# A change to a kernel

A Trainium2 kernel in Tile. Each change is traced through the code before it is run; then its result is given, and at the end why.

## The inputs

From the reference program:

~~~python
D_MODEL = 1024
BATCH = 1
SEQ = 1024
DEPTH = 2
HEAD_DIM = 64
NORM_EPS = 1e-6
A_HEADS = 8
A_WIDTH = A_HEADS * HEAD_DIM
LORA_W = 64
LORA_A = 64
LNX_EPS = 64e-5
B_GROUPS = 8
B_GROUP_DIM = 64
B_WIDTH = B_GROUPS * B_GROUP_DIM
CHUNK = 128
GMLP_LN_EPS = 1e-5
EVEN_MIX = A_WIDTH + B_WIDTH
SHIFT_W = 3 * A_WIDTH + LORA_W + LORA_A
EVEN_IN = SHIFT_W + 2 * B_WIDTH + EVEN_MIX
C_HEADS = 16
C_KV_HEADS = 2
C_GROUP = C_HEADS // C_KV_HEADS
WINDOW = 128
ODD_MIX = C_HEADS * HEAD_DIM
KV_W = C_KV_HEADS * HEAD_DIM
ODD_IN = ODD_MIX + 2 * KV_W + ODD_MIX
N_EVEN = (DEPTH + 1) // 2
N_ODD = DEPTH // 2
kernel_name = "hybrid_rwkv7_gmlp_swa_adaln"
_drawn_inputs = setup_inputs
def setup_inputs(seed: int = 0) -> dict:
    key = jax.random.key(seed)
    ks = jax.random.split(key, 32)
    f32 = jnp.float32
    nrm = lambda k, shape, s: (jax.random.normal(k, shape, f32) * s).astype(f32)
    D = D_MODEL
    return {
        "x": nrm(ks[0], (BATCH, SEQ, D), 1.0),
        "c": nrm(ks[1], (BATCH, D), 1.0),
        "ada_w": nrm(ks[2], (DEPTH, D, 3 * D), 0.2 * D ** -0.5),
        "ada_b": nrm(ks[3], (DEPTH, 3 * D), 0.1),
        "norm_g": 1.0 + nrm(ks[4], (DEPTH, D), 0.02),
        "e_w_in": nrm(ks[5], (N_EVEN, D, EVEN_IN), D ** -0.5),
        "e_mu": jax.random.uniform(ks[6], (N_EVEN, SHIFT_W), f32),
        "e_w0": -0.5 + nrm(ks[7], (N_EVEN, A_WIDTH), 0.5),
        "e_w_up": nrm(ks[8], (N_EVEN, LORA_W, A_WIDTH), 0.5 * LORA_W ** -0.5),
        "e_a0": nrm(ks[9], (N_EVEN, A_WIDTH), 0.5),
        "e_a_up": nrm(ks[10], (N_EVEN, LORA_A, A_WIDTH), 0.5 * LORA_A ** -0.5),
        "e_k_k": 0.85 + nrm(ks[11], (N_EVEN, A_WIDTH), 0.05),
        "e_k_a": 1.0 + nrm(ks[12], (N_EVEN, A_WIDTH), 0.05),
        "e_r_k": nrm(ks[13], (N_EVEN, A_HEADS, HEAD_DIM), 0.1),
        "e_lnx_g": 1.0 + nrm(ks[14], (N_EVEN, A_WIDTH), 0.02),
        "e_lnx_b": nrm(ks[15], (N_EVEN, A_WIDTH), 0.02),
        "e_sg_ln_g": 1.0 + nrm(ks[16], (N_EVEN, B_WIDTH), 0.02),
        "e_sg_ln_b": nrm(ks[17], (N_EVEN, B_WIDTH), 0.02),
        "e_sg_w": nrm(ks[18], (N_EVEN, B_GROUPS, CHUNK, CHUNK), CHUNK ** -0.5),
        "e_sg_b": 1.0 + nrm(ks[19], (N_EVEN, B_GROUPS, CHUNK), 0.02),
        "e_w_out": nrm(ks[20], (N_EVEN, EVEN_MIX, D), EVEN_MIX ** -0.5),
        "o_w_in": nrm(ks[21], (N_ODD, D, ODD_IN), D ** -0.5),
        "o_sinks": nrm(ks[22], (N_ODD, C_HEADS), 0.5),
        "o_w_out": nrm(ks[23], (N_ODD, ODD_MIX, D), ODD_MIX ** -0.5),
        "final_g": 1.0 + nrm(ks[24], (D,), 0.02),
    }
def setup_inputs(seed=0):
    import zlib
    import numpy as np
    out = dict(_drawn_inputs(seed))
    spreads = {}
    factors = {'norm_g': 8.0,
     'e_w0': 28.672,
     'e_w_up': 64.0,
     'e_a0': 3.509,
     'e_a_up': 3.916,
     'e_k_k': 64.0,
     'e_k_a': 8.0,
     'e_r_k': 3.348,
     'e_lnx_g': 64.0,
     'e_lnx_b': 181.674,
     'e_sg_ln_g': 64.0,
     'e_sg_ln_b': 64.0,
     'e_sg_b': 64.0,
     'o_sinks': 200.0,
     'final_g': 22.121,
     'e_sg_w': 3.733,
     'o_w_in': 8.0,
     'o_w_out': 8.0}
    for name, (base, spread) in spreads.items():
        noise = np.random.default_rng([zlib.crc32(name.encode()), seed]).standard_normal(out[name].shape)
        drawn = base * np.exp(spread * noise) if base else spread * noise
        out[name] = __import__('jax').numpy.asarray(drawn.astype(out[name].dtype))
    for name, factor in factors.items():
        out[name] = (out[name] * factor).astype(out[name].dtype)
    return out
~~~

## The kernel

This version passes the check below. Parts that the changes do not touch are left out, as marked.

~~~python
import math
from contextlib import ExitStack
import numpy as np
import concourse.bacc as _bacc
import concourse.bass as bass
import concourse.tile as tile
from concourse import mybir
from concourse._compat import with_exitstack
F32 = mybir.dt.float32
F32R = mybir.dt.float32r
BF16 = mybir.dt.bfloat16
AF = mybir.ActivationFunctionType
# ... lines 13 to 16 left out
P = 128
# ... lines 18 to 39 left out
for _name, _w in (
    ("ident", 128), ("cblk", 128), ("oblk", 128), ("sel", 2), ("mr", 64), ("ma", 64),
    ("lt16", 128), ("m01", 2), ("bm", 2), ("tri", 128), ("alibi", 256),
# ... lines 43 to 49 left out
LAT = {"debt": 0.7, "share": 0.4, "p1": 2.31, "uw": 3.0, "mq": 4.0, "f0": 0.5, "sv0": 4.0, "wo": 2.31, "x1": 6.0, "yf": 7.85, "fetch": 3.85, "unit_norm": 12.0, "c81": 4.0, "qt1": 1.5, "bkt": 1.0, "qt2": 20.0, "qt3": 1.65, "qt4": 1.77, "qt5": 1.2, "qt6": 1.0, "yn": 12.0, "gm_tail1": 1.0, "gm_tail2": 12.0, "lnb": 1.0, "do_ada1": 5.25, "pick1": 0.5, "hop": 1.3, "ada": 8.0}
def _consts():
    c = np.zeros((P, NCON), np.float32)
    def put(name, a):
        c[:, CONSTS[name]:CONSTS[name] + a.shape[1]] = a
# ... lines 55 to 69 left out
    put("m01", np.stack([lane == 0, lane == 1], 1))
# ... lines 71 to 79 left out
def tile_kernel(ctx, tc, x, cons, par, rows, ada, ada0, ew, wup, sgw, sgb, ewo, ow, owo, out, dbg=None):
# ... lines 81 to 90 left out
    def cost(lhsT, rhs):
        n = math.prod(rhs.shape[1:])
        m = math.prod(lhsT.shape[1:])
# ... lines 94 to 99 left out
    def transpose(out, in_, ident):
        clock[0] += 512 / 2400.0
        return nc.tensor.transpose(out, in_, ident)
    V = nc.vector
# ... lines 104 to 106 left out
    wp = ctx.enter_context(tc.tile_pool(name="wp", bufs=2))
# ... lines 108 to 110 left out
    ps = pes.enter_context(tc.tile_pool(name="ps", bufs=2, space=PSUM, reuse_waits="tile"))
# ... lines 112 to 114 left out
        return ps.tile([P, HT], F32, name=name, tag="m", bufs=2)
    def pg(name):
        return ps.tile([P, HT], F32, name=name, tag="g", bufs=1)
    def psc(name):
        return ps.tile([P, HT], F32, name=name, tag="sc", bufs=1)
    def pM():
        return ps.tile([P, HT], F32, name="pM", tag="M", bufs=1)
# ... lines 122 to 137 left out
    V.tensor_scalar(out=ommu, in0=prm[:, COLS["mu"]:COLS["mu"] + 13], scalar1=-1.0, scalar2=1.0, op0=ALU.mult, op1=ALU.add)
    w0h = der[:, 13:17]
    V.tensor_scalar(out=w0h, in0=prm[:, COLS["w0"]:COLS["w0"] + 4], scalar1=0.5, scalar2=None, op0=ALU.mult)
    a0h = der[:, 17:21]
    V.tensor_scalar(out=a0h, in0=prm[:, COLS["a0"]:COLS["a0"] + 4], scalar1=0.5, scalar2=None, op0=ALU.mult)
    kah = der[:, 21:25]
    V.tensor_scalar(out=kah, in0=prm[:, COLS["ka"]:COLS["ka"] + 4], scalar1=0.5, scalar2=None, op0=ALU.mult)
    omka = der[:, 25:29]
    V.tensor_scalar(out=omka, in0=kah, scalar1=-1.0, scalar2=1.0, op0=ALU.mult, op1=ALU.add)
    rkh = der[:, 29:33]
    V.tensor_scalar(out=rkh, in0=prm[:, COLS["rk"]:COLS["rk"] + 4], scalar1=0.5, scalar2=None, op0=ALU.mult)
    lgh = der[:, 33:37]
    V.tensor_scalar(out=lgh, in0=prm[:, COLS["lg"]:COLS["lg"] + 4], scalar1=0.5, scalar2=None, op0=ALU.mult)
    lbh = der[:, 37:41]
    V.tensor_scalar(out=lbh, in0=prm[:, COLS["lb"]:COLS["lb"] + 4], scalar1=0.5, scalar2=None, op0=ALU.mult)
# ... lines 153 to 155 left out
    V.scalar_tensor_tensor(out=cth, in0=cth, scalar=1.0, in1=prm[:, 0:8], op0=ALU.add, op1=ALU.mult)
    V.tensor_scalar(out=cond, in0=cth, scalar1=0.5, scalar2=None, op0=ALU.mult)
# ... lines 158 to 166 left out
        V.tensor_tensor(out=dst, in0=pt[:, 0:nn], in1=prm[:, base:base + nn], op=ALU.add)
# ... lines 168 to 174 left out
        V.tensor_tensor(out=st[:, 2:3], in0=st[:, 0:1], in1=st[:, 1:2], op=ALU.add)
        V.tensor_scalar(out=st[:, 2:3], in0=st[:, 2:3], scalar1=1.0 / D, scalar2=NORM_EPS, op0=ALU.mult, op1=ALU.add)
        G.tensor_tensor(out=st[:, 3:4], in0=st[:, 2:3], in1=nhalf[:, 0:1], op=ALU.pow)
        return st[:, 3:4]
    def h_block(layer, xn, h, c0, pool, pf, bufs, tag):
        hi, lo = h[c0 // HT]
        sl = slice(c0 % HT, c0 % HT + P)
        for g in range(2):
            gs = slice(g * 4, g * 4 + 4)
# ... lines 184 to 194 left out
        raws = [wp.tile([P, 4, P], F32, name="wraw", tag="wraw", bufs=3) for g in range(2)]
# ... lines 196 to 200 left out
    def wsplit(raws, pace=True, E=G):
        hi = wp.tile([P, KC, P], F32R, name="whi", tag="whi", bufs=2)
        lo = wp.tile([P, KC, P], F32R, name="wlo", tag="wlo", bufs=2)
        for g in range(2):
            gs = slice(g * 4, g * 4 + 4)
# ... lines 206 to 241 left out
    BOOST = 1000000
# ... lines 243 to 253 left out
        V.scalar_tensor_tensor(out=dst[:, 1:HT], in0=pt[:, 0:HT - 1], scalar=PC("mu", n), in1=dst[:, 1:HT], op0=ALU.mult, op1=ALU.add)
# ... lines 255 to 259 left out
    def lora_evac(half, pt):
        sl = slice(half * HT, (half + 1) * HT)
# ... lines 262 to 275 left out
    with tc.tile_pool(name="st0", bufs=1, side="right", reuse_waits="tile") as sp, tc.manual_schedule(engines={nc.tensor.engine}):
# ... lines 277 to 295 left out
        def wpiece(i, g):
            gs = slice(g * 4, g * 4 + 4)
# ... lines 298 to 301 left out
        def ada_first(q):
# ... lines 303 to 317 left out
            ks2 = slice(2 * q, 2 * q + 2)
# ... lines 319 to 341 left out
        pts = [pproj("p0"), pproj("p1"), pM(), ps.tile([P, HT], F32, name="py", tag="y", bufs=1)]
# ... lines 343 to 392 left out
    gl = gls.enter_context(tc.tile_pool(name="gl", bufs=1, reuse_waits="tile"))
    res = ExitStack()
    u0 = res.enter_context(tc.tile_pool(name="u0", bufs=1, side="right", reuse_waits="tile"))
    rsol = res.enter_context(tc.tile_pool(name="rsol", bufs=1, side="right", reuse_waits="tile"))
    rcon = rsol.tile([P, NC1 - NC0], F32, name="rcon")
# ... lines 398 to 400 left out
    Z = rsol.tile([P, 8, P], F32, name="Z")
# ... lines 402 to 405 left out
    rows2 = (slice(0, 64), slice(64, 128))
    def utile(u, shape, name):
        return (u1 if u % 2 else u0).tile(shape, F32, name=name, tag=name, bufs=1)
    def tmp(nm, tag="t", bufs=5):
        return (lp if tag == "tp" else rt).tile([P, HT], F32, name=nm, tag=tag, bufs=bufs)
    def norm_scale(pt, sq, scale, eps, op0, op1, nm, pool):
        S.activation(sq, pt, AF.Square)
        st = pool.tile([P, 8], F32, name="ns" + nm, tag="ns" + nm, bufs=2)
        V.tensor_reduce(out=st, in_=sq.rearrange("p (a b) -> p a b", b=64), axis=AX.X, op=ALU.add)
        V.tensor_scalar(out=st, in0=st, scalar1=scale, scalar2=eps, op0=op0, op1=op1)
        iv = pool.tile([P, 8], F32, name="ni" + nm, tag="ni" + nm, bufs=2)
        G.tensor_tensor(out=iv, in0=st, in1=nhalf[:, 0:8], op=ALU.pow)
        V.tensor_tensor(out=sq.rearrange("p (a b) -> p a b", b=64), in0=pt.rearrange("p (a b) -> p a b", b=64), in1=iv.unsqueeze(2).to_broadcast([P, 8, 64]), op=ALU.mult)
    def front(un):
        j, half = un // 2, un % 2
        kS, rS, vS = ks.pop(un)
        ls = slice(half * HT, (half + 1) * HT)
        cj = slice(j * P, (j + 1) * P)
# ... lines 424 to 440 left out
        V.tensor_tensor(out=f, in0=kS, in1=f, op=ALU.mult)
# ... lines 442 to 447 left out
            transpose(pt[:, b * P:(b + 1) * P], kkn[:, b * P:(b + 1) * P], ident)
        sq = tmp("sqk")
        norm_scale(pt, sq, 1e-24, None, ALU.max, ALU.bypass, "k", rt)
        yield LAT["unit_norm"]
        pb = pm("kb")
        for b in range(4):
            transpose(pb[:, b * P:(b + 1) * P], sq[:, b * P:(b + 1) * P], ident)
        S.activation(kkn, pb, AF.Copy)
        kk8 = c8(kkn)
        f8 = c8(f)
        e28 = c8(E2)
        BK = rsol.tile([P, 8, P], F32, name="BK", tag="BK", bufs=1)
        V.tensor_tensor(out=BK[0:64, :, 64:128], in0=f8[0:64], in1=e28[0:64], op=ALU.mult)
        V.tensor_tensor(out=BK[64:128, :, 0:64], in0=f8[64:128], in1=e28[64:128], op=ALU.mult)
        V.scalar_tensor_tensor(out=tha, in0=tha, scalar=1.0, in1=E2, op0=ALU.add, op1=ALU.mult)
        aE8 = c8(tha)
        V.scalar_tensor_tensor(out=BK[0:64, :, 0:64], in0=kk8[0:64], scalar=0.5, in1=aE8[0:64], op0=ALU.mult, op1=ALU.mult)
        V.scalar_tensor_tensor(out=BK[64:128, :, 64:128], in0=kk8[64:128], scalar=0.5, in1=aE8[64:128], op0=ALU.mult, op1=ALU.mult)
        qb = tmp("qb")
        S.activation(qb, rS, AF.Copy, scale=rkh[:, j:j + 1])
        G.tensor_tensor(out=qb, in0=qb, in1=f, op=ALU.mult)
        qh = [rt.tile([P, HT], F32R, name="qh", tag="t", bufs=5) for n in range(2)]
        S.activation(qh[0], qb, AF.Copy)
        G.tensor_tensor(out=qh[1], in0=qb, in1=qh[0].bitcast(F32), op=ALU.subtract)
        pre[0] = un + 1
        yield lambda: scanned[0] >= un - 1
        AR = utile(un, [P, 2, 8, 64], "AR")
        e18 = c8(E1)
        V.scalar_tensor_tensor(out=AR[:, 0, :, 1:64], in0=kk8[:, :, 1:64], scalar=-1.0, in1=e18[:, :, 0:63], op0=ALU.mult, op1=ALU.mult)
        V.tensor_scalar(out=AR[:, 0, :, 0:1], in0=kk8[:, :, 0:1], scalar1=-1.0, scalar2=None, op0=ALU.mult)
        G.tensor_tensor(out=AR[:, 1, :, :], in0=c8(rS), in1=e18, op=ALU.mult)
        dC = lp.tile([P, 8], F32, name="dC", tag="dC", bufs=3)
        G.tensor_copy(dC.unsqueeze(2), e18[:, :, 63:64])
        us[un] = dict(AR=AR, BK=BK, dC=dC)
        solvable[0] = un + 1
        yield LAT["f0"]
        SV = utile(un, [P, 8, 2, 64], "SV")
        pv = pm("vn")
        for q in range(4):
            mm(pv[:, q * P:(q + 1) * P], lhsT=vS[:, q * P:(q + 1) * P], rhs=cblk, start=True, stop=True)
        pv4 = pv.rearrange("p (q e v) -> p q e v", q=4, e=2)
        S.activation(SV[64:128, 0:8:2, 0, :], pv4[0:64, :, 0, :], AF.Copy)
        S.activation(SV[64:128, 1:8:2, 0, :], pv4[64:128, :, 0, :], AF.Copy)
        S.activation(SV[0:64, 0:8:2, 1, :], pv4[0:64, :, 1, :], AF.Copy)
        S.activation(SV[0:64, 1:8:2, 1, :], pv4[64:128, :, 1, :], AF.Copy)
        yield LAT["c81"]
        BR = utile(un, [P, 8, 2, 2, 64], "BR")
        for g in range(2):
            pt = pm("bkt")
            for i in range(4):
                transpose(pt[:, i * P:(i + 1) * P], BK[:, g * 4 + i, :], ident)
            yield LAT["bkt"]
            S.activation(BR[:, g * 4:g * 4 + 4, :, 0, :], pt.rearrange("p (c e k) -> p c e k", c=4, e=2), AF.Copy)
        PA = utile(un, [P, 8, 2, 64], "PA")
        pt = pm("an")
        for i in range(4):
            transpose(pt[:, i * P:(i + 1) * P], AR[:, 0, 2 * i:2 * i + 2, :], ident)
        p4 = pt.rearrange("p (i e k) -> p i e k", i=4, e=2)
        for e in range(2):
            for cp in range(2):
                S.activation(PA[rows2[e], cp:8:2, 1, :], p4[rows2[cp], :, e, :], AF.Copy)
        us[un].update(SV=SV, BR=BR, PA=PA)
        scannable[0] = un + 1
        pq = pm("bon")
        for n in range(2):
            mm(pq, lhsT=oblr, rhs=qh[n], start=n == 0, stop=n == 1)
        yield lambda: posted[0] >= un - 1
        bv = lp.tile([P, HT], F32, name="bv", tag="bv", bufs=2)
        V.tensor_tensor(out=bv, in0=pq, in1=vS, op=ALU.mult)
        us[un].update(bv=bv)
    def solve(un):
        AR, BK = us[un]["AR"], us[un].pop("BK")
        yield LAT["sv0"]
# ... lines 521 to 531 stand in the diff
            cg = slice(g * 4, g * 4 + 4)
            pts = [pm("A"), pM()]
            for i in range(4):
                c = g * 4 + i
                for hd in range(2):
                    hs = rows2[hd]
                    mm(pts[hd][:, i * P:(i + 1) * P], lhsT=BK[hs, c, :], rhs=AR[hs, :, c, :], start=True, stop=True)
            for hd in range(2):
                os = rows2[1 - hd]
                p4 = pts[hd].rearrange("p (c t) -> p c t", t=P)
                V.tensor_tensor(out=BR[:, cg, hd, 1, :], in0=p4[:, :, 64:128], in1=mr4, op=ALU.mult)
                V.tensor_tensor(out=AV[os, cg, :], in0=p4[os, :, 0:64], in1=ma4[os], op=ALU.mult)
                b0 = hd * 64
                for qd in range(2):
                    rows = slice(b0 + qd * 32, b0 + qd * 32 + 32)
                    ac = qd * 32
                    S.activation(Dgv[rows, cg, :, :], p4[rows, :, ac:ac + 32].rearrange("p c (b t) -> p c b t", b=2), AF.Copy)
# ... lines 549 to 562 stand in the diff
            nc_ = i // 2 + 1
# ... lines 564 to 575 stand in the diff
        pt = pm("p1")
        for c in range(8):
            for e in range(2):
                mm(pt[rows2[e], c * 64:c * 64 + 64], lhsT=AV[rows2[1 - e], c, :], rhs=SV[rows2[1 - e], c, e, :], start=True, stop=True, tile_position=(64 - e * 64, e * 64))
# ... lines 580 to 599 stand in the diff
            rs = slice(qd * 32, qd * 32 + 32)
            zc = qd * 32
            if qd % 2:
                V.tensor_copy(Z[rs, :, zc:zc + 32], Zq[rs])
            else:
                S.activation(Z[rs, :, zc:zc + 32], Zq[rs], AF.Copy)
        yield LAT["qt4"]
        p1 = pM()
        p1v = p1.rearrange("p (c t) -> p c t", t=64)
        for c in range(8):
# ... lines 610 to 619 stand in the diff
                mm(p1v[a:a + 32, c, 32:64], lhsT=M1[b:b + 32, c, :], rhs=Zq[b:b + 32, c, :], start=True, stop=True, tile_position=(b, a))
        S.activation(Z[0:32, :, 32:64], p1v[0:32, :, 32:64], AF.Copy)
        S.activation(Z[64:96, :, 96:128], p1v[64:96, :, 32:64], AF.Copy)
        yield LAT["qt6"]
    def prep(un):
        u = us[un]
        AR, SV, BR, PA, dC = (u[k] for k in ("AR", "SV", "BR", "PA", "dC"))
        for g in range(2):
            cg = slice(g * 4, g * 4 + 4)
            pt = pm("uw")
            for i in range(4):
                mm(pt[:, i * P:(i + 1) * P], lhsT=Z[:, g * 4 + i, :], rhs=PA[:, g * 4 + i, :, :], start=True, stop=True)
            p4 = pt.rearrange("p (c a v) -> p c a v", c=4, a=2)
            S.activation(PA[:, cg, 1, :], p4[:, :, 1, :], AF.Copy)
            S.activation(SV[0:64, cg, 0, :], p4[0:64, :, 0, :], AF.Copy)
            S.activation(SV[64:128, cg, 1, :], p4[64:128, :, 0, :], AF.Copy)
        wdone[0] = un + 1
        yield LAT["uw"]
        for g in range(2):
            cg = slice(g * 4, g * 4 + 4)
            pt = pm("mq")
            for i in range(4):
                for e, hs in enumerate(rows2):
                    mm(pt[hs, i * P:(i + 1) * P], lhsT=PA[hs, g * 4 + i, 1, :], rhs=BR[hs, g * 4 + i, e, :, :], start=True, stop=True)
            p4 = pt.rearrange("p (c a v) -> p c a v", c=4, a=2)
            V.tensor_tensor(out=AR[:, 0, cg, :], in0=p4[:, :, 0, :], in1=i2.unsqueeze(1).to_broadcast([P, 4, 64]), op=ALU.add)
            V.tensor_tensor(out=AR[:, 1, cg, :], in0=p4[:, :, 1, :], in1=AR[:, 1, cg, :], op=ALU.add)
        pn = pm("pn")
        for c in range(8):
            for e, hs in enumerate(rows2):
                mm(pn[hs, c * 64:c * 64 + 64], lhsT=BR[:, c, e, 0, :], rhs=SV[:, c, e, :], start=True, stop=True)
        V.tensor_tensor(out=PA[:, :, 0, :], in0=pn.rearrange("p (c v) -> p c v", c=8), in1=dC.unsqueeze(2).to_broadcast([P, 8, 64]), op=ALU.mult)
        yield LAT["mq"]
    def scan(un):
        half, u = un % 2, us[un]
        AR, SV, BR, PA, dC = (u[k] for k in ("AR", "SV", "BR", "PA", "dC"))
        if half:
            V.tensor_copy(PA[:, 0, 1, :], Sst)
        else:
            V.tensor_copy(PA[:, 1, 1, :], PA[:, 0, 0, :])
        yield LAT["hop"]
        pc = psc("chain")
        for c in range(1 - half, 8 - half):
            yc = slice(c * 64, c * 64 + 64)
            for hs in rows2:
                mm(pc[hs, yc], lhsT=AR[hs, 0, c, :], rhs=PA[hs, c, 1, :], start=True, stop=True)
            V.scalar_tensor_tensor(out=PA[:, c + 1, 1, :] if c < 7 else Sst, in0=pc[:, yc], scalar=dC[:, c:c + 1], in1=PA[:, c, 0, :], op0=ALU.mult, op1=ALU.add)
            if c == 4:
                py = ps.tile([P, HT], F32, name="py", tag="y", bufs=1)
                for i in range(8):
                    for e, hs in enumerate(rows2):
                        mm(py[hs, i * 64:i * 64 + 64], lhsT=BR[:, i, e, 1, :], rhs=SV[:, i, e, :], start=i == 0, stop=False)
            if c < 7:
                yield LAT["hop"]
        for c in range(1 - half, 8):
            for hs in rows2:
                mm(py[hs, c * 64:c * 64 + 64], lhsT=AR[hs, 1, c, :], rhs=PA[hs, c, 1, :], start=False, stop=c == 7)
        return py
    def post(un, py):
        j, bv = un // 2, us[un]["bv"]
        sq = tmp("sqy", "tp", 2)
        norm_scale(py, sq, 1.0 / 64, LNX_EPS, ALU.mult, ALU.add, "y", lp)
        yield LAT["yn"]
        pb = pm("yt")
        for b in range(4):
            transpose(pb[:, b * P:(b + 1) * P], sq[:, b * P:(b + 1) * P], ident)
        yc = tmp("yc", "tp", 2)
        y4 = yc.rearrange("p (b c t) -> p b c t", b=4, c=2)
        p4 = pb.rearrange("p (b e t) -> p b e t", b=4, e=2)
        for e in range(2):
            for cp in range(2):
                S.activation(y4[rows2[e], :, cp, :], p4[rows2[cp], :, e, :], AF.Copy)
        V.scalar_tensor_tensor(out=bv, in0=yc, scalar=lgh[:, j:j + 1], in1=bv, op0=ALU.mult, op1=ALU.add)
    def silu2(pt, th):
        S.activation(th, pt, AF.Tanh, scale=0.5)
        V.scalar_tensor_tensor(out=th, in0=th, scalar=1.0, in1=pt, op0=ALU.add, op1=ALU.mult)
    tri = gl.tile([P, P], F32, name="tri")
    nc.scalar.dma_start(out=tri, in_=cons[:, NC1:NC2])
    def ghalf(nm, tag, bufs):
        return gl.tile([P, HT], F32, name=nm, tag=tag, bufs=bufs)
    def gm_consts(j):
        sgwt = gl.tile([P, 2, P], F32, name="sgwt", tag="sgwt", bufs=1)
        nc.scalar.dma_start(out=sgwt, in_=sgw[:, 2 * j:2 * j + 2, :])
        lnb = gl.tile([P, P], F32, name="lnb", tag="lnb", bufs=1)
        nc.scalar.dma_start(out=lnb, in_=rows[3, j * P:(j + 1) * P].partition_broadcast(P))
        bst = gl.tile([P, P], F32, name="bst", tag="bst", bufs=1)
        for g in range(2):
            nc.scalar.dma_start(out=bst[g * 64:g * 64 + 64, :], in_=sgb[2 * j + g, :].partition_broadcast(64))
        return sgwt, lnb, bst
    def gm_tail(j, half, vT):
        sgwt, lnb, bst = gmc[j]
        yield LAT["gm_tail1"]
        if half == 0:
            paced(G.tensor_tensor(out=sgwt, in0=sgwt, in1=tri.unsqueeze(1).to_broadcast([P, 2, P]), op=ALU.mult))
        vn = gl.tile([P, 4, 2, 64], F32, name="vn", tag="vn", bufs=1)
        pv = pg("gvn")
        for i in range(4):
            mm(pv[:, i * P:(i + 1) * P], lhsT=vT[:, i * P:(i + 1) * P], rhs=cblk, start=True, stop=True)
        sq = ghalf("gsq", "gt", 3)
        S.activation(sq, pv, AF.Square)
        st = gl.tile([P, 8], F32, name="gst", tag="gst", bufs=2)
        V.tensor_reduce(out=st, in_=sq.rearrange("p (a d) -> p a d", d=64), axis=AX.X, op=ALU.add)
        V.tensor_scalar(out=st, in0=st, scalar1=1.0 / 64, scalar2=GMLP_EPS, op0=ALU.mult, op1=ALU.add)
        rs = gl.tile([P, 8], F32, name="grs", tag="grs", bufs=2)
        G.tensor_tensor(out=rs, in0=st, in1=nhalf[:, 0:8], op=ALU.pow)
        vg = vn.rearrange("p b g d -> p (b g) d")
        V.tensor_tensor(out=vg, in0=pv.rearrange("p (a d) -> p a d", d=64), in1=rs.unsqueeze(2).to_broadcast([P, 8, 64]), op=ALU.mult)
        yield LAT["gm_tail2"]
        yield lambda: (j, half) in gated_u
        if half == 0:
            pb = pg("lnb")
            for g in range(2):
                mm(pb[g * 64:g * 64 + 64, 0:P], lhsT=lnb[:, g * 64:g * 64 + 64], rhs=sgwt[:, g, :], start=True, stop=True)
            V.tensor_tensor(out=bst, in0=pb[:, 0:P], in1=bst, op=ALU.add)
            yield LAT["lnb"]
        ut = gated_u.pop((j, half))
        px = pg("mix")
        for i in range(4):
            for g in range(2):
                mm(px[g * 64:g * 64 + 64, i * P:(i + 1) * P], lhsT=vn[:, i, g, :], rhs=sgwt[:, g, :], start=True, stop=True)
        mx = ghalf("mx", "gt", 3)
        V.scalar_tensor_tensor(out=mx.rearrange("p (b t) -> p b t", t=P), in0=px.rearrange("p (b t) -> p b t", t=P), scalar=PC("sg", j), in1=bst.unsqueeze(1).to_broadcast([P, 4, P]), op0=ALU.mult, op1=ALU.add)
        V.tensor_tensor(out=ut, in0=mx, in1=ut, op=ALU.mult)
        nc.sync.dma_start(out=y0d[:, 4 + j, half * HT:(half + 1) * HT], in_=ut)
    def do_ada(layer, part):
        for n in range(2):
            acc = ghalf("adacc", "gt", 3)
            c0 = part * D + n * HT
            for k in range(KC):
                raw = gl.tile([P, HT], F32, name="araw", tag="araw", bufs=1)
                nc.sync.dma_start(out=raw, in_=ada[layer, k * P:(k + 1) * P, c0:c0 + HT])
                yield LAT["do_ada1"]
                if k:
                    op = V.scalar_tensor_tensor(out=acc, in0=raw, scalar=cond[:, k:k + 1], in1=acc, op0=ALU.mult, op1=ALU.add)
                else:
                    op = V.tensor_scalar(out=acc, in0=raw, scalar1=cond[:, 0:1], scalar2=None, op0=ALU.mult)
                paced(op)
            yield LAT["ada"]
            if part < 2:
                ada_cols(layer, acc, part, n * 4, 4, pg)
            else:
                pt = pg("adag")
                mm(pt[0:1, :], lhsT=ones[:, 0:1], rhs=acc, start=True, stop=True)
                S.activation(acc[0:1, :], pt[0:1, :], AF.Copy)
# ... lines 764 to 770 stand in the diff
            silu2(pt, gz)
            gzs[2 * j + half] = gz
        return f
    def u_evac(j):
        def f(half, pt):
            uts[j, half] = ghalf("uT", "uT", 2)
            S.activation(uts[j, half], pt, AF.Copy, scale=0.5)
        return f
    def zg_evac(j):
        def f(half, pt):
            gz = ghalf("ggz", "gt", 3)
            silu2(pt, gz)
            ut = uts.pop((j, half))
            G.tensor_tensor(out=ut, in0=gz, in1=ut, op=ALU.mult)
            gated_u[j, half] = ut
        return f
    tailq = []
    def v_evac(j):
        def f(half, pt):
            vT = ghalf("vT", "gt", 3)
            S.activation(vT, pt, AF.Copy)
            tailq.append(gm_tail(j, half, vT))
        return f
    jobs = []
    for j in range(4):
        def zok(j=j):
            return posted[0] >= 2 * j and fronts[0] >= min(j + 1, ZF)
        jobs.append((21 + j, z_evac(j), zok))
    for j in range(4):
        def ok(j=j):
            return fronts[0] >= 2 * j - 1
        for n in (4 + j, j, 8 + j) if j else ():
            jobs.append((n, krv_evac(n, j), ok))
    for j in range(4):
        def gok(j=j):
            return tails[0] >= 2 * j and fronts[0] >= min(j + 1, 3)
        for n, e in ((17 + j, v_evac(j)), (13 + j, u_evac(j)), (25 + j, zg_evac(j))):
            jobs.append((n, e, gok))
    def stream():
        def pick():
            for i, job in enumerate(jobs):
                if job[2]():
                    jobs.pop(i)
                    if 17 <= job[0] < 21:
                        gmc[job[0] - 17] = gm_consts(job[0] - 17)
                    return job[1], wfetch(ew[job[0]]), job[0]
            return None
        for i in range(4):
            if i == 1:
                cur = pick()
            pt = yield from gproj(ws[i], 1)
            FIRST[i][1](1, pt)
            if i == 1:
                w = wsplit(cur[1])
        while cur:
            nxt = pick()
            pt = yield from gproj(w, 0)
            cur[0](0, pt)
            if nxt:
                wn = wsplit(nxt[1])
            pt = yield from gproj(w, 1)
            if cur[2] < 12:
                yield lambda: (solvable, pre, fronts)[cur[2] // 4][0] >= 2 * (cur[2] % 4)
            cur[0](1, pt)
            while jobs and nxt is None:
                nxt = pick()
                if nxt is None:
                    yield LAT["pick1"]
                else:
                    yield LAT["fetch"]
                    wn = wsplit(nxt[1])
            cur = nxt
            if cur:
                w = wn
        done["h1"] = new_h()
    def prioritised(gen, offset):
        val = None
        while True:
            with tc.high_priority(offset=offset):
                try:
                    val = next(gen)
                except StopIteration:
                    return
            yield val
    def fronts_thread():
        for un in range(8):
            yield lambda: len(ks.get(un, ())) == 3 and solving[0] >= un
            yield from prioritised(front(un), BOOST)
            fronts[0] = un + 1
    def solve_thread():
# ... lines 861 to 866 stand in the diff
        scanned[0] = un + 1
        threads.append([1, post_gen(un, py), clock[0], None])
    def post_gen(un, py):
        yield from prioritised(post(un, py), BOOST)
        yield lambda: un in gzs
        j, half = un // 2, un % 2
        gz = gzs.pop(un)
        V.scalar_tensor_tensor(out=gz, in0=us.pop(un)["bv"], scalar=lbh[:, j:j + 1], in1=gz, op0=ALU.add, op1=ALU.mult)
        nc.sync.dma_start(out=y0d[:, j, half * HT:(half + 1) * HT], in_=gz)
        posted[0] = un + 1
    def prep_thread():
        for un in range(8):
            yield lambda: solved[0] > un
            yield from prioritised(prep(un), BOOST)
            prepped[0] = un + 1
    def scan_thread():
        for un in range(8):
            yield lambda: prepped[0] > un
            yield from prioritised(scan_gen(un), 2 * BOOST)
    def tail_thread():
        while tails[0] < 8:
            yield lambda: bool(tailq)
            yield from tailq.pop(0)
            tails[0] += 1
    def ada_thread():
        yield lambda: fronts[0] >= 1
        for layer, part in ((1, 0), (1, 1), (0, 2), (1, 2)):
            yield from do_ada(layer, part)
        done["ada"] = True
    x1d = dp.tile([T, D], F32, name="x1d")
    done = {}
    stored = [0]
    def wo0_thread():
        wo = done["wo0"] = []
        pool = None
        def alloc(i):
            if i < 6:
                return [rt.tile([P, HT], F32R, name="wo", tag="krv" if i < 3 else "t", bufs=6 if i < 3 else 5) for n in range(2)] if i < 5 else \
                    [rt.tile([P, HT], F32R, name="wo", tag=t, bufs=b) for t, b in (("t", 5), ("wupt", 1))]
            if i == 6:
                t = rt.tile([P, 2, HT], F32R, name="wo", tag="lora")
                return [t[:, 0, :], t[:, 1, :]]
            return [pool.tile([P, HT], F32R, name="wo", tag="wo", bufs=18) for n in range(2)]
        yield lambda: fronts[0] == 8
        for i in range(16):
            if i == 7:
                yield lambda: wdone[0] == 8 and scanned[0] >= 7
                res.close()
                pool = wes.enter_context(tc.tile_pool(name="woB", bufs=1, side="right", reuse_waits="tile"))
            raw = wp.tile([P, HT], F32, name="woraw", tag="wraw", bufs=3)
            nc.sync.dma_start(out=raw, in_=ewo[i // 2 * P:(i // 2 + 1) * P, i % 2 * HT:(i % 2 + 1) * HT])
            yield LAT["wo"]
            hi, lo = alloc(i)
            wo.append((hi, lo))
            a = S.activation(hi, raw, AF.Copy)
            b = (V if i % 2 else G).tensor_tensor(out=lo, in0=raw, in1=hi.bitcast(F32), op=ALU.subtract)
            paced(a, b)
        done["wo"] = True
    def x1_tail(b, x1):
        for n in range(2):
            nc.sync.dma_start(out=x1d[b * P:(b + 1) * P, n * HT:(n + 1) * HT], in_=x1[n])
        r = rms_scale(x1, gl, pg)
        for n in range(2):
            V.tensor_scalar(out=x1[n], in0=x1[n], scalar1=r, scalar2=None, op0=ALU.mult)
        yield LAT["x1"]
        h_block(1, x1, done["h1"], b * P, gl, pm, 3, "gt")
        stored[0] += 1
    def out0_thread():
        yield lambda: "h1" in done and "wo" in done and "ada" in done and posted[0] >= 7 and tails[0] >= 7
        gate = []
        for n in range(2):
            ns = slice(n * HT, (n + 1) * HT)
            g, b = gl.tile([P, HT], F32, name="gate", tag="uT", bufs=2), gl.tile([P, HT], F32, name="gateb", tag="gt", bufs=3)
            nc.scalar.dma_start(out=g, in_=gated[0, ns].partition_broadcast(P))
            nc.scalar.dma_start(out=b, in_=rows[0, ns].partition_broadcast(P))
            V.tensor_tensor(out=g, in0=g, in1=b, op=ALU.add)
            gate.append(g)
        wo = done["wo0"]
        def fetch(b):
            raws = [wp.tile([P, 4, P], F32, name="wraw", tag="wraw", bufs=3) for g in range(2)]
            for g in range(2):
                nc.sync.dma_start(out=raws[g], in_=y0d[:, g * 4:g * 4 + 4, b * P:(b + 1) * P])
            return raws
        nxt = fetch(0)
        yield LAT["yf"]
        for b in range(NB):
            if nxt is None:
                yield lambda: posted[0] == 8 and tails[0] == 8
                nxt = fetch(b)
                yield LAT["yf"]
            yh, yl = wsplit(nxt, True, V)
            nxt = None
            if b + 1 < NB and (b + 1 < 4 or posted[0] == 8 and tails[0] == 8):
                nxt = fetch(b + 1)
            yield lambda: stored[0] >= b - 1
            xt = [lp.tile([P, HT], F32, name="xr", tag=t, bufs=2) for t in ("bv", "gz")]
            for n in range(2):
                nc.scalar.dma_start(out=xt[n], in_=x[b * P:(b + 1) * P, n * HT:(n + 1) * HT])
            for n in range(2):
                ns = slice(n * HT, (n + 1) * HT)
                pt = pproj("op")
                for k in range(KC):
                    for m, (u, w) in enumerate(((yh, 0), (yh, 1), (yl, 0))):
                        mm(pt, lhsT=u[:, k, :], rhs=wo[2 * k + n][w], start=(k == 0 and m == 0), stop=(k == KC - 1 and m == 2))
                        yield 0.0
                V.tensor_tensor(out=pt, in0=pt, in1=gate[n], op=ALU.mult)
                V.tensor_tensor(out=xt[n], in0=pt, in1=xt[n], op=ALU.add)
            threads.append([3, x1_tail(b, xt), clock[0], None])
            if b == NB - 2:
                raws = wfetch(ow[8])
        done["w8"] = wsplit(raws)
        raws = wfetch(ow[9])
        yield lambda: stored[0] >= 4
        done["k0"] = yield from gproj(done["w8"], 0, done["h1"])
# ... lines 981 to 987 stand in the diff
        while threads:
            threads.sort(key=lambda t: t[0])
            live = []
            for t in threads:
                if t[3] is not None and t[3]():
                    t[3], t[2] = None, clock[0]
                if t[3] is None:
                    live.append(t)
            assert live, "no thread can go on"
            ready = [t for t in live if t[2] <= clock[0] + 1e-9]
            go = next((t for t in ready if t[0] >= 6), None) if debt > LAT["debt"] else None
            go = go or (ready[0] if ready else None)
            if go is None:
                go = min(live, key=lambda t: t[2])
                debt = max(0.0, debt - (go[2] - clock[0]))
                clock[0] = go[2]
            t0 = clock[0]
            try:
                v = next(go[1])
            except StopIteration:
                threads.remove(go)
                continue
            debt = max(0.0, debt + (clock[0] - t0) * (LAT["share"] if go[0] < 6 else -1.0))
            if callable(v):
                go[3] = v
            else:
                go[2] = clock[0] + v
    with tc.manual_schedule(engines={nc.tensor.engine}):
        drive()
    wes.close()
    rfs.close()
    gls.close()
    les.close()
    pes.close()
    if "x1" in dbg:
        nc.sync.dma_start(out=dbg["x1"], in_=x1d)
    h = done["h1"]
    ps = ctx.enter_context(tc.tile_pool(name="ps1", bufs=2, space=PSUM, reuse_waits="tile"))
    def p1(tag):
        return ps.tile([P, HT], F32, name="p" + tag, tag=tag, bufs=2)
    ypl = ctx.enter_context(tc.tile_pool(name="ypl", bufs=1, side="right", reuse_waits="tile"))
    y = ypl.tile([P, KC, T], F32, name="y1")
    at = ctx.enter_context(tc.tile_pool(name="at", bufs=1, side="right", reuse_waits="tile"))
    nsink = at.tile([P, 16], F32, name="nsink")
    nc.scalar.dma_start(out=nsink, in_=rows[4, 0:16].partition_broadcast(P))
    V.tensor_scalar(out=nsink, in0=nsink, scalar1=-1.0, scalar2=None, op0=ALU.mult)
    alibi = at.tile([P, 2 * P], F32, name="alibi")
    nc.scalar.dma_start(out=alibi, in_=cons[:, NC2:NCON])
    KH = [at.tile([P, T], F32R, name=f"KH{g}") for g in range(2)]
    KL = [at.tile([P, T], F32R, name=f"KL{g}") for g in range(2)]
    for half in range(2):
        sl = slice(half * HT, (half + 1) * HT)
        pt = proj(done["w8"], h, half) if half else done["k0"]
        for g in range(2):
            a = slice(g * 64, g * 64 + 64)
            o = slice(64 - g * 64, 128 - g * 64)
            S.activation(KH[g][a, sl], pt[a, :], AF.Copy)
            V.tensor_tensor(out=KL[g][a, sl], in0=pt[a, :], in1=KH[g][a, sl].bitcast(F32), op=ALU.subtract)
            V.tensor_copy(KH[g][o, sl], KH[g][a, sl].bitcast(F32))
            V.tensor_copy(KL[g][o, sl], KL[g][a, sl].bitcast(F32))
    VV = at.tile([P, NB, 2, 2, 64], F32R, name="VV")
    for half in range(2):
        vt = at.tile([P, HT], F32, name="vt", tag="zth", bufs=2)
        S.activation(vt, proj(done["w9"], h, half) if half else done["v0"], AF.Copy)
        pt = p1("T")
        for i in range(4):
            transpose(pt[:, i * P:(i + 1) * P], vt[:, i * P:(i + 1) * P], ident)
        p5 = pt.rearrange("p (b g d) -> p b g d", b=4, g=2)
        vb = slice(half * 4, half * 4 + 4)
        for g in range(2):
            S.activation(VV[:, vb, g, 0, :], p5[:, :, g, :], AF.Copy)
            V.tensor_tensor(out=VV[:, vb, g, 1, :], in0=p5[:, :, g, :], in1=VV[:, vb, g, 0, :].bitcast(F32), op=ALU.subtract)
    N1 = 4
    def attend(n, half, Q, bias):
        g = n // 4
        for i2 in range(2):
            po = ps.tile([P, 2, 2, P], F32, name="po", tag="O", bufs=2)
            for i1 in range(2):
# ... lines 1066 to 1070 left out
                pS3 = p1("S").rearrange("p (e k) -> p e k", e=2)
                Sx = at.tile([P, 2, 2 * P + 2], F32, name="Sx", tag="Sx", bufs=5)
                nm = at.tile([P, 2], F32, name="nm", tag="nm", bufs=4)
                sm = at.tile([P, 2], F32, name="sm", tag="sm", bufs=4)
                G.tensor_copy(Sx[:, :, 2 * P:2 * P + 1], nsink[:, 2 * n:2 * n + 2].unsqueeze(2))
# ... lines 1076 to 1078 left out
                for e in range(2):
                    hd = 2 * n + e
                    V.tensor_tensor_reduce(out=Sx[:, e, off:2 * P], in0=pS3[:, e, 0:nk], in1=bias[e][:, off:], scale=1.0,
                                           scalar=nsink[:, hd:hd + 1], op0=ALU.add, op1=ALU.min, accum_out=nm[:, e:e + 1])
                pr = Sx
                for e in range(2):
                    S.activation(pr[:, e, off:2 * P + 1], Sx[:, e, off:2 * P + 1], AF.Exp, bias=nm[:, e:e + 1], scale=-1.0, accum_out=sm[:, e:e + 1])
# ... lines 1086 to 1090 left out
                pT = p1("T")
# ... lines 1092 to 1098 left out
                ks = slice(2 - nkb, 2)
# ... lines 1100 to 1107 left out
            ysl = slice(half * HT + i2 * 2 * P, half * HT + (i2 + 1) * 2 * P)
# ... lines 1109 to 1115 left out
    def zgate(n, w, half):
        sl = slice(half * HT, (half + 1) * HT)
# ... lines 1118 to 1120 left out
        V.scalar_tensor_tensor(out=y[:, n, sl], in0=th, scalar=1.0, in1=pt, op0=ALU.add, op1=ALU.mult)
    def qproj(n, w, half):
        pt = proj(w, h, half)
        Q = []
        for e in range(2):
            a = slice(e * 64, e * 64 + 64)
            o = slice(64 - e * 64, 128 - e * 64)
# ... lines 1128 to 1153 left out
    for n in range(KC):
        bias = biases(n)
        for half in range(2 if n < N1 else 1):
            with tc.high_priority(offset=BOOST):
# ... lines 1158 to 1164 left out
            raw = wp.tile([P, HT], F32, name="wraw", tag="wraw", bufs=3)
# ... lines 1166 to 1169 left out
    for n in range(N1, KC):
        with tc.high_priority(offset=BOOST):
# ... lines 1172 to 1175 left out
    def half_tiles(name, tag, bufs, src, dt=F32):
        ts = [at.tile([P, HT], dt, name=name, tag=tag, bufs=bufs) for n in range(2)]
        for n in range(2):
            nc.scalar.dma_start(out=ts[n], in_=src(slice(n * HT, (n + 1) * HT)))
# ... lines 1180 to 1183 left out
        V.tensor_tensor(out=gate[n], in0=gate[n], in1=gb[n], op=ALU.add)
    fg = half_tiles("fg", "zth", 2, lambda ns: rows[2, ns].partition_broadcast(P))
    for b in range(NB):
        sl = slice(b * P, (b + 1) * P)
# ... lines 1188 to 1190 left out
        V.tensor_tensor(out=yl, in0=y[:, :, sl], in1=yh.bitcast(F32), op=ALU.subtract)
# ... lines 1192 to 1209 left out
        V.tensor_scalar(out=st[:, 0:1], in0=st[:, 0:1], scalar1=1.0 / D, scalar2=NORM_EPS, op0=ALU.mult, op1=ALU.add)
# ... lines 1211 to 1221 left out
def _layout(i):
# ... lines 1223 to 1234 left out
    def tiles(w):
        n = w.shape[1] // P
# ... lines 1237 to 1252 left out
def kernel(**inputs):
    from concourse.bass_utils import run_bass_kernel_spmd as _run
    arrays = _layout(inputs)
    nc = _bacc.Bacc("TRN2", target_bir_lowering=False, num_devices=1)
    args = {
        k: nc.dram_tensor(k, a.shape, mybir.dt.from_np(a.dtype), kind="ExternalInput").ap()
# ... lines 1259 to 1265 left out
~~~

## The check

Each version is built for the chip and then run in the instruction-level simulator with its race detector on. The run must end, and the outputs must be finite and agree with the reference within bounds. A version can fail by a data race, a semaphore race, a deadlock, NaN or inf, wrong values, a read of memory that it has not written, or a refusal by the build. The simulator fills memory that was never written with NaN and refuses most reads of bytes that still belong to an earlier tile. Tile gives a tile its slot at its first write; tiles of one tag take their slots in the order in which the code first writes them, while other ready work may be reordered; a deadlock over slots is found when the kernel is built.

## Change 1, to the kernel above

~~~diff
--- before.py
+++ after.py
@@ -521,11 +521,11 @@
         yield lambda: scannable[0] > un
         SV, BR, PA = (us[un][k] for k in ("SV", "BR", "PA"))
         AV = rsol.tile([P, 8, 64], F32, name="AV", tag="AV", bufs=1)
-        def qt(nm, shape=(16, 16)):
-            return rsol.tile([P, *shape], F32, name=nm, tag="q", bufs=5)
-        Dg = qt("Dg")
+        def qt(nm, tag, shape=(16, 16), bufs=1):
+            return rsol.tile([P, *shape], F32, name=nm, tag=tag, bufs=bufs)
+        Dg = qt("Dg", "Dg")
         Dgv = Dg.rearrange("p (b c) t -> p c b t", b=2)
-        N21 = rsol.tile([P, 8, 32], F32, name="N21", tag="N21", bufs=1)
+        N21 = rsol.tile([P, 8, 32], F32, name="N21", tag="N21", bufs=2)
         mr4 = RC("mr", 64).unsqueeze(1).to_broadcast([P, 4, 64])
         ma4 = RC("ma", 64).unsqueeze(1).to_broadcast([P, 4, 64])
         for g in range(2):
@@ -549,14 +549,15 @@
                 S.activation(N21[b0:b0 + 32, cg, :], p4[b0:b0 + 32, :, 32:64], AF.Copy)
             yield LAT["qt1"]
         solving[0] = un + 1
-        LN = rsol.tile([P, 16, 32], F32, name="LN", tag="LN", bufs=1)
-        V.transpose(LN, Dg.rearrange("p x t -> p t x").unsqueeze(2).to_broadcast([P, 16, 2, 16]))
         LT = rsol.tile([P, 16, 8], F32, name="LT", tag="LT", bufs=1)
         S.activation(LT.rearrange("p a b -> p (a b)"), RC("lt16", 128), AF.Copy)
         m01 = RC("m01", 2)
-        Lf = qt("Lf")
-        V.tensor_scalar(out=Lf, in0=LN[:, :, 0:16], scalar1=m01[:, 0:1], scalar2=None, op0=ALU.mult)
-        V.scalar_tensor_tensor(out=Lf, in0=LN[:, :, 16:32], scalar=m01[:, 1:2], in1=Lf, op0=ALU.mult, op1=ALU.add)
+        Lf = qt("Lf", "Lf")
+        for x in (slice(0, 8), slice(8, 16)):
+            LN = qt("LN", "LN", (8, 32))
+            V.transpose(LN, Dg[:, :, x].rearrange("p x t -> p t x").unsqueeze(2).to_broadcast([P, 8, 2, 16]))
+            V.tensor_scalar(out=Lf[:, x, :], in0=LN[:, :, 0:16], scalar1=m01[:, 0:1], scalar2=None, op0=ALU.mult)
+            V.scalar_tensor_tensor(out=Lf[:, x, :], in0=LN[:, :, 16:32], scalar=m01[:, 1:2], in1=Lf[:, x, :], op0=ALU.mult, op1=ALU.add)
         V.memset(Lf.rearrange("p a b -> p (a b)")[:, 0:256:17], 1.0)
         LTt = LT.rearrange("p i c -> p c i")
         for i in range(1, 16):
@@ -564,12 +565,12 @@
             pr = rsol.tile([P, 8, 16], F32, name="pr", tag="pr", bufs=1)
             V.tensor_tensor(out=pr[:, 0:nc_, 0:i + 1], in0=Lf[:, i:i + 1, 0:i + 1].to_broadcast([P, nc_, i + 1]), in1=LTt[:, 0:nc_, 0:i + 1], op=ALU.mult)
             V.tensor_reduce(out=LT[:, i, 0:nc_], in_=pr[:, 0:nc_, 0:i + 1], axis=AX.X, op=ALU.add)
-        Tm = qt("Tm")
+        Tm = qt("Tm", "LN")
         V.transpose(Tm.rearrange("p x (k r) -> p k r x", r=2), LTt.unsqueeze(2).to_broadcast([P, 8, 2, 16]))
-        ZT = qt("ZT", (8, 32))
+        ZT = qt("ZT", "Z3", (8, 32), 3)
         V.tensor_tensor(out=ZT.rearrange("p c (b t) -> p b c t", b=2), in0=Tm.rearrange("p (b c) t -> p b c t", b=2),
                         in1=RC("bm", 2).unsqueeze(2).unsqueeze(3).to_broadcast([P, 2, 8, 16]), op=ALU.mult)
-        Zq = qt("Zq", (8, 32))
+        Zq = qt("Zq", "Z3", (8, 32), 3)
         V.transpose(Zq, ZT)
         Df = Dg.rearrange("p x t -> p (x t)")
         yield LAT["p1"]
@@ -580,20 +581,25 @@
         S.activation(PA[:, :, 0, :], pt.rearrange("p (c v) -> p c v", c=8), AF.Copy)
         yield LAT["qt2"]
         p1 = pM()
-        p2 = p1[:, 256:384].rearrange("p (c t) -> p c t", t=16)
         for c in range(8):
             for qd in range(4):
                 a = qd * 32
                 mm(p1[a:a + 32, c * 32:c * 32 + 32], lhsT=Df[a:a + 16, 112 + c * 16:144 + c * 16], rhs=ZT[a:a + 16, c, :], start=True, stop=True, tile_position=(a, a))
-        M0 = qt("M0", (8, 32))
+        M0 = qt("M0", "Z3", (8, 32), 3)
         S.activation(M0, p1[:, 0:256].rearrange("p (c t) -> p c t", t=32), AF.Copy)
+        us[un].update(N21=N21, Zq=Zq, M0=M0)
+    def invert(un):
+        N21, Zq, M0 = (us[un].pop(k) for k in ("N21", "Zq", "M0"))
+        def qt(nm, tag, shape=(16, 16), bufs=1):
+            return rsol.tile([P, *shape], F32, name=nm, tag=tag, bufs=bufs)
         yield LAT["qt3"]
+        p2 = pM()[:, 0:128].rearrange("p (c t) -> p c t", t=16)
         for c in range(8):
             for qd in range(4):
                 a = qd * 32
                 mm(p2[a:a + 32, c, :], lhsT=M0[a:a + 32, c, :], rhs=Zq[a:a + 32, c, 16:32], start=True, stop=True, tile_position=(a, a))
         V.tensor_tensor(out=Zq[:, :, 16:32], in0=Zq[:, :, 16:32], in1=p2, op=ALU.add)
-        Tq = qt("Tq", (8, 32))
+        Tq = qt("Tq", "Z3", (8, 32), 3)
         V.transpose(Tq, Zq)
         yield lambda: wdone[0] >= un
         for qd in range(4):
@@ -610,10 +616,11 @@
             for hd in range(2):
                 a, b = hd * 64, hd * 64 + 32
                 mm(p1v[b:b + 32, c, 0:32], lhsT=N21[a:a + 32, c, :], rhs=Tq[a:a + 32, c, :], start=True, stop=True, tile_position=(a, b))
-        M1 = qt("M1", (8, 32))
+        M1 = N21
         S.activation(M1[32:64], p1v[32:64, :, 0:32], AF.Copy)
         S.activation(M1[96:128], p1v[96:128, :, 0:32], AF.Copy)
         yield LAT["qt5"]
+        p1v = pM().rearrange("p (c t) -> p c t", t=64)
         for c in range(8):
             for hd in range(2):
                 a, b = hd * 64, hd * 64 + 32
@@ -764,7 +771,7 @@
                 nc.sync.dma_start(out=gated[layer:layer + 1, n * HT:(n + 1) * HT], in_=acc[0:1, :])
     us, gzs, uts, gated_u, gmc = {}, {}, {}, {}, {}
     solving, solved, fronts, posted, tails, scanned = [0], [0], [0], [0], [0], [0]
-    solvable, pre, scannable, wdone, prepped = [0], [0], [0], [0], [0]
+    halved, solvable, pre, scannable, wdone, prepped = [0], [0], [0], [0], [0], [0]
     def z_evac(j):
         def f(half, pt):
             gz = lp.tile([P, HT], F32, name="gz", tag="gz", bufs=2)
@@ -861,6 +868,11 @@
         for un in range(8):
             yield lambda: solvable[0] > un
             yield from prioritised(solve(un), BOOST)
+            halved[0] = un + 1
+    def invert_thread():
+        for un in range(8):
+            yield lambda: halved[0] > un
+            yield from prioritised(invert(un), BOOST)
             solved[0] = un + 1
     def scan_gen(un):
         py = yield from scan(un)
@@ -981,7 +993,7 @@
         done["w9"] = wsplit(raws)
         done["v0"] = yield from gproj(done["w9"], 0, done["h1"])
     wes = ExitStack()
-    threads = [[0, scan_thread(), 0.0, None], [1, prep_thread(), 0.0, None], [1, solve_thread(), 0.0, None], [2, fronts_thread(), 0.0, None],
+    threads = [[0, scan_thread(), 0.0, None], [1, prep_thread(), 0.0, None], [1, invert_thread(), 0.0, None], [1, solve_thread(), 0.0, None], [2, fronts_thread(), 0.0, None],
                [4, tail_thread(), 0.0, None], [5, ada_thread(), 0.0, None], [6, stream(), 0.0, None], [5, wo0_thread(), 0.0, None], [7, out0_thread(), 0.0, None]]
     def drive():
         clock[0] = debt = 0.0
~~~

### Trace

1. The hunks, in diff order.
 - `qt` gains a tag and a count. `Dg` has its own tag with one buffer, and `N21` goes to two.
 - `LN` shrinks to two (8,32) pieces. `Lf` is filled in halves.
 - `Tm` shares tag `LN`. `ZT` and `Zq` move to tag `Z3` with three buffers.
 - `M0` also moves to `Z3`. `solve` ends there and the new `invert` takes `N21`, `Zq`, `M0` from `us[un]`. `p2` gets its own `pM()`, and `Tq` is in `Z3`.
 - `M1` becomes an alias of `N21`, and the last matmuls get a fresh `pM()`.
 - `halved` is added. `solve_thread` sets it, `invert_thread` sets `solved`, and `threads` gains an entry.

2. Space in `rsol`, per partition. Before: tag q is 5 x 1024 bytes, `N21` 1024 and `LN` 16·32·4 = 2048, together 8192. After: `Dg` 1024, `Lf` 1024, `LN`/`Tm` 1024, `Z3` 3072 and `N21` 2048, together 8192. No growth.

3. Does the halved transpose keep its indices? `Dg` is [P,16,16] as (x,t), and `Dg[:, :, x]` slices t. After `p x t -> p t x` it is [P,8,16], broadcast to [P,8,2,16], which is 8 blocks of 32. The output `LN` is [P,8,32]. The Trainium skill's Vector engine page says that the transpose works in 32x32 blocks, so block t of the whole becomes block t-8 of the second half. `Lf[:, x, :]` takes that same t range on its first free axis. For t=0 the piece is slice(0,8) row 0, and for t=15 it is slice(8,16) row 7. All 16 rows are written before the memset of the diagonal. The values match the old form, and three free dimensions are used as before.

4. Tag `LN`, one buffer: first writes come in the order LN(0:8), LN(8:16), `Tm`. The second `LN` needs the first one's two readers, both earlier Vector instructions. `Tm` needs the second's readers, again earlier. The next unit's `LN` needs `Tm`'s reader, the `ZT` multiply. No cycle.

5. Tags `Dg` and `Lf`, one buffer. `Dg(1)` is written by ScalarE in solve(1), after `Df`'s matmuls of solve(0), because `solve_thread` runs the units in sequence and `Df` is last read before `halved`. `Lf(0)` is last read in the loop of 15. Both release without needing anything later.

6. Tag `Z3`, three buffers: could solve(1) take a slot that invert(0) still needs? Within one unit the order is `ZT`, `Zq`, `M0`, then `Tq` in invert. `Tq(0)` can take `ZT(0)`'s slot, whose readers are the `Zq` transpose and the `M0` matmuls. The danger is ZT(1) and Zq(1) coming before Tq(0). With ZT(0) and M0(0) reused, Tq(0) would then find only slots held by Zq(0), ZT(1), Zq(1). The trace order must be checked.

7. Let T be the clock at `halved[0] = 1`. invert(0) starts at T and yields `qt3` 1.65, after which the `p2` matmuls and `Tq` are traced in one step. solve(1) yields `sv0` 4.0, waits on `scannable`, then yields `qt1` 1.5 twice before `ZT`, so 7.0 at the earliest. If the clock jumps past both, `ready[0]` prefers the invert entry: it has the same number 1, the sort is stable, and it stands ahead of solve. Therefore `Tq(0)` is traced before `ZT(1)`.

8. A middle unit: invert(3) starts only when invert(2) has ended, and invert(2) waits `wdone[0] >= 2`, which is prep(1)'s first step, available once `solved` reaches 2. That chain takes a few units of time. solve(3) takes at least 4 + 3 + 2.31 + 20 = 29.3 after solve(2), so invert(2), about 5.6 plus that wait, is over. Unit 7 has no successor. The order ZT, Zq, M0, Tq per unit therefore holds.

9. Slots with that order: ZT0 s0, Zq0 s1, M0 s2, Tq0 s0. ZT1 takes M0's slot after the `p2` matmuls. Zq1 and M0(1) take the slots of Zq0 and Tq0, whose last readers are invert(0)'s `Z` copies and matmuls. Those are traced before solve(1)'s `M0` matmuls, and TensorE is scheduled by hand in trace order, so the releases do not stand behind their waiters.

10. PSUM tag M, one buffer. Is any tile held across a yield, so that solve(1)'s `pts=[pm("A"), pM()]` could block TensorE? `p1` of `M0` is filled and copied in one step. `p2` is filled and added before the next yield. The p1v for `N21` is read by the two `M1` copies before `qt5`. The last p1v is new after `qt5` and read before `qt6`. The old `p1v` spanning `qt5` is exactly what the fresh `pM()` ends. Each owner's evacuation waits only on earlier work.

11. Unwritten bytes in these banks: `p2` is written on four quadrants and 8·16 columns, all that the add reads. The new p1v is written on rows 0-31 and 64-95, columns 32:64, and the `Z` copies read exactly those. Every matmul has `start=True` without later accumulation, so bank-wide bit clearing loses nothing, as the Trainium skill's PSUM page describes.

12. `M1 = N21`: does the alias destroy a live input? `N21` is written at rows 0-31 and 64-95 (`b0 = hd * 64`), and read there as lhsT with `a = hd*64`. `M1` is written at 32:64 and 96:128, and read at `b = hd*64+32`. The rows are disjoint, the shape (8,32) is the same, and every read row has a writer. N21(1) has the second slot; N21(2) waits for invert(0).

13. Shared state with solve one unit ahead: of the threads only invert writes `Z`, after `wdone[0] >= un`, so prep(un-1)'s reads are traced first. AR, BR, SV, PA alternate u0/u1, and front(un+2) still waits `scanned[0] >= un+1`. `us[un]` is popped only in `post_gen`, after invert and prep. `halved` is bound before the threads run, and `invert` defines its own `qt`. `res.close()` waits for `wdone[0] == 8`, after all inverts.

14. Can the driver stall? invert(un) needs prep(un-1), which needs invert(un-1). That is a chain without a loop. The yields of `front` can only delay solve(un+1), which helps step 7.

15. Forecast: no fault follows from the printed lines. The riskiest access is `Tq = qt("Tq", "Z3", (8, 32), 3)` with only three slots. It is closed by `LAT["qt3"]` 1.65 against `sv0` plus two `qt1`, together with the thread order. A shifted interleaving elsewhere is the residual risk. A pass is expected.

Verdict before the run: it passes the check (chance of passing: 87 in 100).

### Result

The version passed the check.

## Why change 1 passed

A near version deadlocked:

~~~text
DeadlockException: Deadlock detected!
Tile sgwt_4403 (needed by I-4404, InstDMACopy from kernel.py::708) is waiting for a slot of tag 'sgwt' (without tag= or offset=, a tile's tag is its name) of pool 'gl' (bufs=1); all of that tag's slots are held by sgwt_1608.
Tile lnb_4405 (needed by I-4406, InstDMACopy from kernel.py::710) is waiting for a slot of tag 'lnb' (without tag= or offset=, a tile's tag is its name) of pool 'gl' (bufs=1); all of that tag's slots are held by lnb_1610.
[cut]
~~~

From that version to this one:

~~~diff
--- before.py
+++ after.py
@@ -582,5 +582,4 @@
         yield LAT["qt2"]
         p1 = pM()
-        p2 = p1[:, 256:384].rearrange("p (c t) -> p c t", t=16)
         for c in range(8):
             for qd in range(4):
@@ -589,10 +588,11 @@
         M0 = qt("M0", "Z3", (8, 32), 3)
         S.activation(M0, p1[:, 0:256].rearrange("p (c t) -> p c t", t=32), AF.Copy)
-        us[un].update(N21=N21, Zq=Zq, M0=M0, p2=p2)
+        us[un].update(N21=N21, Zq=Zq, M0=M0)
     def invert(un):
-        N21, Zq, M0, p2 = (us[un].pop(k) for k in ("N21", "Zq", "M0", "p2"))
+        N21, Zq, M0 = (us[un].pop(k) for k in ("N21", "Zq", "M0"))
         def qt(nm, tag, shape=(16, 16), bufs=1):
             return rsol.tile([P, *shape], F32, name=nm, tag=tag, bufs=bufs)
         yield LAT["qt3"]
+        p2 = pM()[:, 0:128].rearrange("p (c t) -> p c t", t=16)
         for c in range(8):
             for qd in range(4):
@@ -621,4 +621,5 @@
         S.activation(M1[96:128], p1v[96:128, :, 0:32], AF.Copy)
         yield LAT["qt5"]
+        p1v = pM().rearrange("p (c t) -> p c t", t=64)
         for c in range(8):
             for hd in range(2):
~~~

The easiest place to break was PSUM tag `M`, which has one buffer (`tag="M", bufs=1`). Splitting `solve` lets solve(un+1) run between the steps of invert(un), and solve itself calls `pM()` in `pts = [pm("A"), pM()]`. A tile of that tag may therefore not be written by matmuls after a yield at which the other thread can take the slot.

Two lines keep this: `p2 = pM()[:, 0:128]...` after `qt3`, read by the add before the next yield, and `p1v = pM().rearrange(...)` after `qt5`, read by the two `Z` copies before `qt6`.

The near version differs in exactly these. It carried `p2`, a view of `p1`, through `us[un]` across `qt3`, and kept one `p1v` across `qt5`. If solve(un+1) traces its `pM()` matmuls in such a gap, TensorE, whose order is set by hand, waits for a slot whose release needs matmuls queued behind it. The printed message names only `sgwt` and `lnb` waiting in pool `gl`, likely victims downstream: `sgwt` is freed by the mix matmuls on the same TensorE queue. The rest of the message is cut, and no printed line of it names tag `M`; that tag follows from the lines that differ. The rule, one slot per buffer and a deadlock found at build, comes from the code and the check's text.

On a chip. No chip run of this version is shown, and a pass in the simulator leaves that open.

The trace in hindsight. The forecast was right. Step 10 decided it: it asked whether a tag `M` tile is held across a yield and found the fresh `pM()` after `qt5`; the new `p2` is closed there too. Step 15 ranks `Z3` as riskiest; the near run has the same `Z3` lines, so it does not test that ranking.

Step 7's "7.0 at the earliest" recounts: 4.0 + 1.5 + 1.5 = 7.0, since solve's other delays, `LAT["p1"]` 2.31 and `qt2` 20.0, come after `ZT`. Step 8's 4 + 3 + 2.31 + 20 = 29.31 agrees with its 29.3. Step 2's 8192 on both sides recounts. The wait that step 13 names, `scanned[0] >= un - 1`, is printed. The pass settles the doubt over slot order.

To carry over. When a generator is split so that two units interleave, check for each one-buffer tag that both threads use whether any tile of it is still written or read after a yield, above all where an engine's order is set by hand.
